# A change to a kernel

A Trainium2 kernel in raw Bass. Each change is traced through the code before it is run; then its result is given, and at the end why.

## The inputs

From the reference program:

~~~python
D_MODEL = 1024
BATCH = 1
SEQ = 1024
DEPTH = 1
DEC_BATCH = 8
DEC_SEQ = 1
PAST_LEN = 1024
PAGE_SIZE = 128
N_META = 16
N_HEADS = 8
HEAD_DIM = 64
ATTN_DIM = N_HEADS * HEAD_DIM
IDX_HEADS = 4
IDX_DIM = 64
IDX_SCALE = (IDX_HEADS * IDX_DIM) ** -0.5
TOPK_MAX = 256
CONV_DIM = 512
CONV_WIDTH = 3
D_FF = 2816
FFN_CONV_WIDTH = 3
ROPE_THETA = 10000.0
EPS = 1e-6
Q_BLOCK = 128
IN_SIZES = (ATTN_DIM, ATTN_DIM, ATTN_DIM, IDX_HEADS * IDX_DIM, IDX_DIM, IDX_HEADS,
            CONV_DIM, CONV_DIM, CONV_DIM, D_MODEL, D_MODEL)
IN_COLS = sum(IN_SIZES)
kernel_name = 'hybrid_dsa_shortconv_decode_step'
_drawn_inputs = setup_inputs
def setup_inputs(seed: int = 0) -> dict:
    key = jax.random.key(seed)
    ks = jax.random.split(key, 24)
    n_pages = PAST_LEN // PAGE_SIZE
    n_phys = (DEC_BATCH * n_pages * 5) // 4
    nrm = lambda k, shape, scale=1.0: jax.random.normal(k, shape, jnp.float32) * scale
    page_table = jax.random.permutation(ks[7], n_phys)[:DEC_BATCH * n_pages].reshape(DEC_BATCH, n_pages).astype(jnp.int32)
    return {
        'x_prompt': nrm(ks[0], (BATCH, SEQ, D_MODEL)),
        'x_sample': nrm(ks[1], (DEC_BATCH, DEC_SEQ, D_MODEL)),
        'cache_k': nrm(ks[2], (DEPTH, n_phys, PAGE_SIZE, N_HEADS, HEAD_DIM)),
        'cache_v': nrm(ks[3], (DEPTH, n_phys, PAGE_SIZE, N_HEADS, HEAD_DIM)),
        'cache_kidx': nrm(ks[4], (DEPTH, n_phys, PAGE_SIZE, IDX_DIM)),
        'state_conv': nrm(ks[5], (DEPTH, DEC_BATCH, CONV_WIDTH - 1, CONV_DIM)),
        'state_ffn_conv': nrm(ks[6], (DEPTH, DEC_BATCH, FFN_CONV_WIDTH - 1, D_FF)),
        'page_table': page_table,
        'meta_tokens': nrm(ks[8], (N_META, D_MODEL)),
        'attn_norm_w': 1.0 + nrm(ks[9], (DEPTH, D_MODEL), 0.01),
        'w_in': nrm(ks[10], (DEPTH, D_MODEL, IN_COLS), D_MODEL ** -0.5),
        'q_norm_w': 1.0 + nrm(ks[11], (DEPTH, HEAD_DIM), 0.01),
        'k_norm_w': 1.0 + nrm(ks[12], (DEPTH, HEAD_DIM), 0.01),
        'conv_w': nrm(ks[13], (DEPTH, CONV_WIDTH, CONV_DIM), CONV_WIDTH ** -0.5),
        'w_o_attn': nrm(ks[14], (DEPTH, ATTN_DIM, D_MODEL), ATTN_DIM ** -0.5),
        'w_o_conv': nrm(ks[15], (DEPTH, CONV_DIM, D_MODEL), CONV_DIM ** -0.5),
        'w_merge': nrm(ks[16], (DEPTH, D_MODEL, D_MODEL), D_MODEL ** -0.5),
        'ffn_norm_w': 1.0 + nrm(ks[17], (DEPTH, D_MODEL), 0.01),
        'w_up': nrm(ks[18], (DEPTH, D_MODEL, 2 * D_FF), D_MODEL ** -0.5),
        'ffn_conv_w': nrm(ks[19], (DEPTH, FFN_CONV_WIDTH, D_FF), FFN_CONV_WIDTH ** -0.5),
        'ffn_conv_b': nrm(ks[20], (DEPTH, D_FF), 0.01),
        'w_down': nrm(ks[21], (DEPTH, D_FF, D_MODEL), D_FF ** -0.5),
    }
def setup_inputs(seed=0):
    import zlib
    import numpy as np
    out = dict(_drawn_inputs(seed))
    spreads = {}
    factors = {'attn_norm_w': 4.272,
     'q_norm_w': 64.0,
     'k_norm_w': 38.898,
     'ffn_norm_w': 33.674,
     'ffn_conv_b': 45.814,
     'cache_k': 3.222,
     'cache_v': 3.324,
     'cache_kidx': 3.5}
    for name, (base, spread) in spreads.items():
        noise = np.random.default_rng([zlib.crc32(name.encode()), seed]).standard_normal(out[name].shape)
        drawn = base * np.exp(spread * noise) if base else spread * noise
        out[name] = __import__('jax').numpy.asarray(drawn.astype(out[name].dtype))
    for name, factor in factors.items():
        out[name] = (out[name] * factor).astype(out[name].dtype)
    return out
~~~

## The kernel

This version passes the check below. Parts that the changes do not touch are left out, as marked.

~~~python
from contextlib import ExitStack
import numpy as np
import concourse.bass as bass
from concourse import mybir
F32 = mybir.dt.float32
F32R = mybir.dt.float32r
I32 = mybir.dt.int32
ALU = mybir.AluOpType
ACT = mybir.ActivationFunctionType
AX = mybir.AxisListType
ds = bass.ds
P = 128
D = 1024
KD = D // P
NMETA = 16
TPR = 1040
NS = 8
T = TPR + NS
CH = 352
NCH = 3
TP = CH * NCH
C0 = 10
CW = 346
# ... lines 24 to 27 left out
NH, HD = 8, 64
IH = 4
NB = 9
LR = 24
PAGES = 8
PAST = PAGES * P
# ... lines 34 to 37 left out
NEG = -1.0e30
TAKEN = -3.0e38
N_KI, N_QI, N_G0, N_KQ, N_V, N_CONV, N_GATE, N_O, N_MERGE, N_UP = 0, 1, 3, 5, 13, 17, 29, 43, 51, 59
N_TILES = N_UP + 2 * NF
C_ID, C_ONES, C_CM, C_E24, C_OH, C_BD, C_NM, C_DIAG, C_ZP, C_ROWP, C_EPS, C_CM8 = (
    0, 128, 256, 384, 448, 456, 968, 992, 1000, 1032, 1033, 1034)
C_SEL = C_CM8 + 32
C_END = C_SEL + 128
W_AN, W_FN, W_QK, W_CW, W_CS, W_FW, W_FB, W_FS = 0, 8, 16, 24, 36, 100, 166, 188
W_END = W_FS + NF * 16
S_W = [P * (b + 1) for b in range(8)] + [TP]
S_OFF = {}
_o = 0
for _b in range(2, NB):
    S_OFF[_b] = _o
    _o += S_W[_b]
S_TOTAL = _o
ROWS = [P] * 8 + [LR]
# ... lines 56 to 62 left out
def build(nc, io):
    ctx = ExitStack()
    with ctx:
        base = -(-nc.sbuf_base // 32) * 32
        arena = ctx.enter_context(nc.sbuf_tensor("arena", [P, (nc.sbuf_usable_end - base) // 4 - 16], F32))
        def at(name, shape, off, dt=F32):
            n = 4
            for s in shape[1:]:
                n *= s
            assert base + off + n <= nc.sbuf_usable_end, (name, off, n)
            return nc.alloc_sbuf_tensor_at(name, shape, dt, offset=base + off)
        R = 4 * TP
        WRAW = [at(f"WRAW{b}", [P, KD, P], 4096 * b) for b in range(2)]
# ... lines 76 to 80 left out
        QKT = at("QKT", [P, 8, TP], o1)
# ... lines 82 to 88 left out
        S = at("S", [P, S_TOTAL], o3)
# ... lines 90 to 93 left out
        EV = [at(f"EV{b}", [P, TP], o4 + b * R) for b in range(2)]
# ... lines 95 to 101 left out
        RD = at("RD", [32, 1024], o2 + 2 * R)
# ... lines 103 to 112 left out
        CB = at("CB", [P, TP], o5)
        U = at("U", [P, TP + 2], o5 + R)
        TC = [at(f"TC{j}", [P, TP], o5 + 2 * R + 64 + j * R) for j in range(3)]
        o7 = 134080
        XH = at("XH", [P, KD, TP], o7, F32R)
        XL = at("XL", [P, KD, TP], o7 + 8 * R, F32R)
        oc = o7 + 16 * R
        CK = at("CK", [P, C_END], oc)
        WV = at("WV", [P, W_END], oc + 4800)
# ... lines 122 to 126 left out
        SM = at("SM", [P, 64], om + 1472)
# ... lines 128 to 134 left out
        HQ = [at(f"HQ{b}", [P, NB * P], oh[b], F32R) for b in range(2)]
        HKH = [at(f"HKH{b}", [P, TP], oh[b] + 4608, F32R) for b in range(2)]
        HKL = [at(f"HKL{b}", [P, TP], oh[b] + 4608 + R, F32R) for b in range(2)]
        LD = at("LD", [P, PAGES, NS, NH], om + 1984)
# ... lines 139 to 145 stand in the diff
        GLAST = at("GLAST", [P, TP], 183232)
# ... lines 147 to 154 stand in the diff
        COH = at("COH", [P, 4, TP], o2, F32R)
        COL = at("COL", [P, 4, TP], o2 + 4 * R, F32R)
        og = o2 + 8 * R
        SGA = [at(f"SGA{b}", [P, TP], og + b * R) for b in range(2)]
        SGC = [at(f"SGC{b}", [P, TP], og + (2 + b) * R) for b in range(2)]
        MT = [at(f"MT{b}", [P, TP], og + (4 + b) * R) for b in range(2)]
        CRAW = [at(f"CRAW{b}", [P, TP], 115584 + b * R) for b in range(4)]
# ... lines 162 to 180 left out
        PS = [ctx.enter_context(nc.psum_tensor(f"PS{b}", [P, NCH, 512], F32)) for b in range(2)]
        PXX = ctx.enter_context(nc.psum_tensor("PX", [P, 2, 512], F32))
        PX = [PXX[:, b, :] for b in range(2)]
# ... lines 184 to 186 left out
        ps_all = [t[:, :, 0:CH] for t in PS]
        ps_c = [t[:, :, 0:CW] for t in PS]
        ps_y = [t[:, :, 0:YW] for t in PS]
        EARLY = (ACC, ROT2[1])
        def v3(ap):
            return ap.rearrange("p (c t) -> p c t", c=NCH)
        ident = CK[:, C_ID:C_ID + P]
# ... lines 194 to 196 left out
        gates_d = nc.dram_tensor("gates", (16, P, TP), F32, kind="Internal").ap()
        q_d = nc.dram_tensor("decode_q", (1, NS * 512), F32, kind="Internal").ap()
        conv_d = nc.dram_tensor("convout", (4, P, TP), F32, kind="Internal").ap()
        def sem(name):
            return ctx.enter_context(nc.semaphore(name))
# ... lines 202 to 205 left out
        ps_free = [sem(f"ps_free{b}") for b in range(2)]
# ... lines 207 to 212 left out
        r_ev, r_rot, r_cos, r_out, r_ms, r_rt, r_rc, r_bc, r_nrm = (
            sem(s) for s in ("r_ev", "r_rot", "r_cos", "r_out", "r_ms", "r_rt", "r_rc", "r_bc", "r_nrm"))
        act_step, dve_step, pool_step = sem("act_step"), sem("dve_step"), sem("pool_step")
# ... lines 216 to 218 left out
        qz_c, kip_t, kip_c, di_mm, di_relu, zz_c, wds_c, ds_mm, s8_c = (
            sem(s) for s in ("qz_c", "kip_t", "kip_c", "di_mm", "di_relu", "zz_c", "wds_c", "ds_mm", "s8_c"))
        v_t, v_c = sem("v_t"), sem("v_c")
        c_u, c_t, c_out = sem("c_u"), sem("c_t"), sem("c_out")
        c_dma = sem("c_dma")
        g_dma = [sem(f"g_dma{b}") for b in range(2)]
        ki_raw = sem("ki_raw")
        g_last, v_low, d_z = sem("g_last"), sem("v_low"), sem("d_z")
        held = sem("held")
        out_done, k_saved, ki_saved, v_saved = (sem(s) for s in ("out_done", "k_saved", "ki_saved", "v_saved"))
        q_t, q_c, q_dma, qb_in, qa_c, v_high = (
            sem(s) for s in ("q_t", "q_c", "q_dma", "qb_in", "qa_c", "v_high"))
        ring_in = [[sem(f"ring_in{b}{h}") for h in range(2)] for b in range(2)]
        qb_odd = sem("qb_odd")
        k_prod, k_red = sem("k_prod"), sem("k_red")
        hd_hi, hd_lo, a_vl, a_qk, a_lg, a_max, a_nm, a_exp, a_rc, a_tm, a_ta, a_pv, a_o = (
            sem(s) for s in ("hd_hi", "hd_lo", "a_vl", "a_qk", "a_lg", "a_max", "a_nm", "a_exp", "a_rc", "a_tm", "a_ta", "a_pv", "a_o"))
        d_l, d_p, d_exp, d_t, d_c, d_o, d_at, at_t, at_h, at_l = (
            sem(s) for s in ("d_l", "d_p", "d_exp", "d_t", "d_c", "d_o", "d_at", "at_t", "at_h", "at_l"))
        co_in = [sem(f"co_in{b}") for b in range(4)]
        co_h, co_l, co_lp = sem("co_h"), sem("co_l"), sem("co_lp")
        sg_in = [sem(f"sg_in{b}") for b in range(2)]
# ... lines 241 to 247 left out
        HEAD_1, HEAD_0 = (1, 2, 3), (8, 10, 12)
        FREE = 2
        NU = len(UNITS)
        KT_N = [-(-S_W[b] // P) for b in range(NB)]
        BATCHES = []
# ... lines 253 to 273 left out
        def _(sp):
# ... lines 275 to 349 left out
            def value_pages(s, b, wait=None):
                for p in range(PAGES):
# ... lines 352 to 354 left out
                    sp.dma_start(RING[b][:, p, :],
                                 io["cache_v"][ds(page, 1), :, :].rearrange("a p d -> p (a d)")).then_inc(ring_in[b][p // 4], 16)
            for b in range(2):
                value_pages(b, b)
            with sp.Fori(1, NS // 2) as i:
                for b in range(2):
                    value_pages(2 * i + b, b, lambda h: sp.wait_ge(a_pv, NU * (i - 1) + 8 * b + 4 * h + 6 + FREE))
# ... lines 362 to 368 stand in the diff
            sp.wait_ge(a_o, 4 * NU + FREE)
            sp.wait_ge(g_dma[0], 112)
            sp.wait_ge(g_dma[1], 128)
            sp.wait_ge(g_last, 16)
            def load_next(n, b, k):
                sp.wait_ge(w_lo[b], k)
                load(n, b)
# ... lines 376 to 383 stand in the diff
            with sp.Fori(1, 4) as i:
                for a in range(2):
                    out_tiles(2 * i, a, False)
                    load_next(N_O + 2 + 2 * i + a, 1 - a, 22 + i + a)
# ... lines 388 to 416 left out
            sp.wait_ge(ki_saved, 16)
# ... lines 418 to 424 stand in the diff
                if extra:
                    extra()
# ... lines 427 to 433 stand in the diff
                    if c == 1 and mid1:
                        mid1()
                last.then_inc(mm[b], 1)
# ... lines 437 to 490 left out
            def decode_scores(s):
                pe.wait_ge(kip_c, s + 1)
                for par in range(2):
                    last = nc.tensor.matmul(PS[par][0:32, 2, :], QZ[par * HD:(par + 1) * HD, s, :],
# ... lines 495 to 502 stand in the diff
            for b in range(2, NB):
                for h in range(IH):
                    if u < 2:
                        pe.wait_ge(ps_free[u], 3 - u)
# ... lines 507 to 586 left out
            def turn_queries():
                pe.wait_ge(r_nrm, 1)
                for j in range(4):
# ... lines 590 to 596 stand in the diff
                    turn_queries()
                if j == 2:
# ... lines 599 to 608 stand in the diff
                b, e = UNITS[u]
                if u % NB == 0:
                    pe.wait_ge(hd_lo, 6 * i + 3 * e + 3)
                pe.wait_ge(a_max, NU * i + u - 1 + FREE)
                if S_W[b] > 1024:
                    pe.wait_ge(a_o, NU * i + u - 3 + FREE)
                pe.sem_inc(held, 1)
                for c0 in range(0, S_W[b], 512):
                    w = min(512, S_W[b] - c0)
                    for p, keys in enumerate((HKH, HKL)):
                        last = nc.tensor.matmul(PS[u % 2][:, c0 // 512, 0:w], HQ[e][:, b * P:(b + 1) * P],
                                                keys[e][:, c0:c0 + w], start=(p == 0), stop=(p == 1))
                last.then_inc(a_qk, 1)
# ... lines 622 to 633 left out
            def pv(u, i, extra=None):
# ... lines 635 to 648 left out
                if extra:
                    last = extra(u, i) or last
                last.then_inc(a_pv, 1)
            def attend(i, last, extra=None):
                def more(u):
                    return u < NU or not last
# ... lines 655 to 698 stand in the diff
                if u < 2:
                    return nc.tensor.matmul(px_dec[h][0:64, :], PTN[:, :], VT[0:LR, 8, cols], start=True, stop=True) if i == 3 else None
                pe.wait_ge(v_low, 2 * PAGES * i + k - h + 2)
                for x in range(2):
                    q = k - h + x
                    for y, v in enumerate((VH[q % 8][:, cols], RINGL[q // 8][:, q % 8, cols])):
                        last = nc.tensor.matmul(px_dec[h], PZ[:, q % 8, :], v, start=(x == 0 and y == 0), stop=(x == 1 and y == 1))
                return last
            pe.sem_inc(a_pv, FREE)
# ... lines 708 to 713 stand in the diff
                attend(i, i == 3, decode_values)
            def out_part(b, q):
                for c in range(NCH):
                    for kk in range(4):
                        xh, xl = ((AH, AL), (COH, COL))[q]
# ... lines 719 to 822 left out
        def _(act):
# ... lines 824 to 833 left out
            def norm_squares(src, k, sq, acc, r):
                if k >= 3:
                    act.wait_ge(n_acc, (KD - 1) * r + k - 2)
                dst = acc if k == 0 else sq[k % 2]
# ... lines 838 to 849 left out
            for k in range(KD):
                act.wait_ge(x_in[k], 16)
                norm_squares(XT, k, EV, ACC, 0)
            hi(1, 0)
            act.wait_ge(const_in, 16)
            norm_rest(ROT + EV, 0)
# ... lines 856 to 864 stand in the diff
            qzf = QZ[:, :, :].rearrange("p s c -> p (s c)")
            def query_heads(t, b):
                act.wait_ge(i_out, t + 2)
                for e in range(2):
                    rows = slice(e * HD, (e + 1) * HD)
                    nc.scalar.copy(QS[2 * t + e][rows, 0:TP], EV[b][rows, :]).then_inc(i_hi, 1)
# ... lines 871 to 969 left out
            for c, src in enumerate((PX[0][0:16, 0:CH], PX[1][0:16, 0:CH], PX[0][32:48, 0:CH])):
                nc.scalar.activation(RS[:, c * CH:(c + 1) * CH], src, ACT.Sqrt, bias=eps[0:16, :],
                                     scale=1.0 / HD).then_inc(r_rt, 1)
# ... lines 973 to 991 left out
            def conv(i, first):
                for a in range(2):
                    j = 2 * i + a
                    for q in range(3):
# ... lines 996 to 999 left out
                        if q == 2:
                            act.wait_ge(c_u, j + 1)
# ... lines 1002 to 1008 stand in the diff
                                nc.scalar.activation(TC[w][:, TPR:T], WV[:, ds(W_CS + 16 * j + 8 * w, 8)], ACT.Copy,
                                                     scale=WV[:, ds(W_CW + 3 * j + w, 1)])
                            nc.scalar.copy(UT[:, ds(j, 1), :].rearrange("p a t -> p (a t)"), U[:, TPR:TPR + 10]).then_inc(c_t, 1)
                            if j == 0:
                                act.wait_ge(q_t, 1)
                                nc.scalar.copy(QTOK[:, :], PX[1][0:32, :]).then_inc(q_c, 1)
                                act.wait_ge(q_c, 1)
                                act.dma_start(q_d.rearrange("a (s d) -> (a s) d", s=NS), QTOK[NMETA:NMETA + NS, :]).then_inc(q_dma, 16)
                        act.wait_ge(mm[b], k + 1)
                        if not (first and a == 0):
                            if q < 2:
                                act.wait_ge(c_u, j)
# ... lines 1021 to 1027 stand in the diff
            act.dma_start(io["o_u"], UT[:, :, :]).then_inc(out_done, 16)
            act.wait_ge(c_u, 4)
            def gate(b, k, i, hk, dst=None, done=None):
                if hk is not None:
                    hi(1 - b, hk)
                act.wait_ge(mm[b], k + 1)
# ... lines 1034 to 1042 stand in the diff
                    act.sem_inc(held, 1)
                copy_part(i, e, part)
            def copy_part(i, e, part):
                rows = slice(e * HD, (e + 1) * HD)
# ... lines 1047 to 1067 left out
            gate(0, 20, 6, 20)
            hi(0, 21)
            act.wait_ge(k_red, KLAST_HIGH + 1)
            act.wait_ge(r_nrm, 9)
# ... lines 1072 to 1086 stand in the diff
                for t, k0, nk in BATCHES[u]:
                    act.wait_ge(a_tm, NBAT * (i + 1) + t + 1)
                    act.wait_ge(a_pv, NU * i + u - 1 + FREE)
                    _t_copy(nc.scalar.copy, PTB[u % 2], PX[t % 2], k0, nk, S_W[b], ROWS[b], a_ta)
            def expo(u, i):
                u, i = unit(u, i)
                b, e = UNITS[u]
                act.wait_ge(a_nm, NU * i + u + 1)
# ... lines 1095 to 1111 stand in the diff
                if q >= 8:
                    act.wait_ge(a_pv, NU * i + q - 4 + FREE)
                elif not (isinstance(i, int) and i == 0):
                    act.wait_ge(a_pv, NU * (i - 1) + q + 12 + FREE)
                nc.scalar.copy(VH[q % 8][:, :], RING[q // 8][:, q % 8, :]).then_inc(v_high, 1)
            def attend(i, last):
                for u in range(NU):
                    if u + 2 < NU or not last:
# ... lines 1120 to 1133 stand in the diff
                        nc.scalar.copy(VLAST[:, :], VT[0:32, 8, ds(i * P, P)]).then_inc(a_vl, 1)
                    if u in HEAD_0 and not last:
                        head_part(i + 1, 0, HEAD_0.index(u))
            act.sem_inc(a_ta, FREE)
            expo(0, 0)
# ... lines 1139 to 1145 stand in the diff
            with act.Fori(1, 3) as i:
                attend(i, False)
            attend(3, True)
            act.wait_ge(a_pv, 4 * NU + FREE)
            hi(1, 21)
            act.wait_ge(a_o, 4 * NU + FREE)
            act.wait_ge(k_saved, 16)
# ... lines 1153 to 1159 stand in the diff
                nc.scalar.copy(AH[:, :, t * P:t * P + w],
                               at_banks[t % 4][:, :].rearrange("p (j t) -> p j t", j=4)[:, :, 0:w]).then_inc(at_h, 1)
            act.wait_ge(d_at, 1)
            nc.scalar.copy(AH[:, :, TPR:T], PS[0][:, 1, 0:32].rearrange("p (j t) -> p j t", j=4)).then_inc(at_h, 1)
            nc.scalar.mul(AH[:, :, T:TP], CK[:, 0:32].rearrange("p (j t) -> p j t", j=4), 0.0).then_inc(at_h, 1)
# ... lines 1165 to 1177 left out
            nc.scalar.activation(RB[:, :].rearrange("p (c t) -> p c t", c=NCH), ps_c[0], ACT.Sqrt, bias=eps,
                                 scale=1.0 / D).then_inc(n_rt, 1)
            K0 = N_UP // 2
            def gate_half(i, a, first):
# ... lines 1182 to 1186 left out
                nc.scalar.activation(TG[a][:, :], G[a][:, Y0 - 2:NC - 2], ACT.Copy,
                                     scale=WV[:, ds(W_FW + 3 * f, 1)]).then_inc(f_t0, 1)
# ... lines 1189 to 1218 left out
        def _(pool):
# ... lines 1220 to 1254 left out
            lo(0, 8)
            lo(1, 8)
# ... lines 1257 to 1263 stand in the diff
                    st = 1 + 2 * j
                    for q in range(3):
# ... lines 1266 to 1268 left out
                        lo(1 - b, k if b == 0 else k + 1)
                        if q == 1:
# ... lines 1271 to 1286 stand in the diff
                rows, other = slice(e * HD, (e + 1) * HD), slice((1 - e) * HD, (2 - e) * HD)
                pool.wait_ge(hd_hi, 6 * i + 3 * e + 1 + part)
                pool.sem_inc(held, 1)
                if part == 0:
                    nc.gpsimd.tensor_tensor(HQ[e][other, 0:TP], QKT[rows, ds(4 + i, 1), :].rearrange("p a t -> p (a t)"),
                                            HQ[e][rows, 0:TP].bitcast(F32), ALU.subtract).then_inc(hd_lo, 1)
                else:
                    half = part - 1
                    nc.gpsimd.tensor_tensor(HKL[e][half * HD:(half + 1) * HD, :],
                                            QKT[rows, ds(i, 1), :].rearrange("p a t -> p (a t)"),
                                            HKH[e][rows, :].bitcast(F32), ALU.subtract).then_inc(hd_lo, 1)
                pool.wait_ge(hd_lo, 6 * i + 3 * e + 1 + part)
                pool.sem_inc(held, 1)
            def value_low(q, i):
                pool.wait_ge(v_high, 2 * PAGES * i + q + 1)
                pool.sem_inc(held, 1)
                nc.gpsimd.tensor_tensor(RINGL[q // 8][:, q % 8, :], RING[q // 8][:, q % 8, :],
                                        VH[q % 8][:, :].bitcast(F32), ALU.subtract).then_inc(v_low, 1)
                pool.wait_ge(v_low, 2 * PAGES * i + q + 1)
                pool.sem_inc(held, 1)
            def attend(i, last):
                for u in range(NU):
# ... lines 1309 to 1316 stand in the diff
                for g in range(g0, g1):
                    s, c = g // PAGES, g // 2 % 4
                    if g % PAGES == 0:
                        pool.wait_ge((qb_in, qb_odd)[s % 2], 16 * (s // 2 + 1))
                    if g % 2 == 0:
                        pool.wait_ge(ring_in[c // 2][c % 2], 32 * (g // 8 + 1))
# ... lines 1323 to 1344 stand in the diff
                lo(n % 2, n // 2)
# ... lines 1346 to 1368 left out
        def _(dve):
# ... lines 1370 to 1489 left out
            def topk(blocks, between={}, pages={}):
                last = {}
                for turn in range(TOPK // 8):
# ... lines 1493 to 1496 left out
                    for what in range(2):
                        if 2 * turn + what in pages:
                            reduce_pages(*pages[2 * turn + what])
                        for x, b in enumerate(blocks):
# ... lines 1501 to 1503 left out
                            if what == 0:
                                ins = nc.vector.max(M8[x][0:ROWS[b], :], s)
                            else:
                                ins = nc.vector.match_replace(s, M8[x][0:ROWS[b], :], s, TAKEN)
# ... lines 1508 to 1513 left out
            topk([5, 4], {0: 2, 3: 3, 6: 4, 10: 5, 13: 6, 16: 7}, {52 + x: (x, x + 1) for x in range(12)})
# ... lines 1515 to 1523 stand in the diff
                r, w = ROWS[b], S_W[b]
                dve.wait_ge(a_qk, NU * i + u + 1)
                before = BATCHES[(u - 2) % NU][-1][0] + 1
# ... lines 1527 to 1541 left out
            def out(u, i):
# ... lines 1543 to 1548 left out
                ins = nc.vector.tensor_scalar(AT[0:r, b, ds(i * P + e * HD, HD)], px_out[u % 2][0:r, :],
                                              SM[0:r, 36 + u:37 + u], None, ALU.mult)
                od = OD[:, (u % 2) * 256:(u % 2 + 1) * 256]
                if u >= 2:
                    of_sample = CK[:, ds(C_OH + 2 * i + (u - 2) // PAGES, 1)]
                    if isinstance(i, int) and i == 0 and u < 4:
                        ins = nc.vector.tensor_scalar(od, px_dec[u % 2], of_sample, None, ALU.mult)
                    else:
                        dve.wait_ge(a_o, NU * i + u - 1 + FREE)
                        ins = nc.vector.scalar_tensor_tensor(out=od, in0=px_dec[u % 2], scalar=of_sample, in1=od,
                                                             op0=ALU.mult, op1=ALU.add)
                elif isinstance(i, int) and i == 3:
                    dve.wait_ge(a_o, NU * i + u - 1 + FREE)
                    ins = nc.vector.tensor_tensor(od[0:64, :], od[0:64, :], px_dec[u % 2][0:64, :], ALU.add)
                ins.then_inc(a_o, 1)
            def attend(i, last):
                for u in range(NU):
                    if u + 2 < NU or not last:
                        logits(u + 2, i)
# ... lines 1568 to 1577 stand in the diff
                    dve.wait_ge(d_c, 2 * g + 2)
                    pages = slice(4 * g, 4 * g + 4)
                    nc.vector.tensor_tensor(PZ[:, pages, 64:P], PX[g][:, 0:256].rearrange("p (a c) -> p a c", a=4),
                                            PZ[:, pages, 0:64].bitcast(F32), ALU.subtract).then_inc(d_z, 1)
            def decode_max():
                dve.wait_ge(d_l, 1)
                step(nc.vector.reduce_max(SM[0:64, 54:55], PS[1][0:64, :, :].rearrange("p c t -> p (c t)")[:, 0:PAST + LR], AX.X))
# ... lines 1585 to 1591 stand in the diff
            with dve.Fori(1, 3) as i:
                attend(i, False)
            attend(3, True)
            dve.wait_ge(d_exp, 1)
            dve.wait_ge(d_c, 4)
            step(nc.vector.reciprocal(SM[:, 58:59], SM[:, 57:58]))
            dve.wait_ge(a_o, 4 * NU + FREE)
            for h in range(2):
                cols = slice(h * 256, (h + 1) * 256)
                nc.vector.scalar_tensor_tensor(out=OD[:, cols], in0=OD[:, cols], scalar=SM[:, 58:59],
                                               in1=CK[:, C_BD + h * 256:C_BD + (h + 1) * 256],
# ... lines 1603 to 1609 stand in the diff
                nc.vector.tensor_tensor(AL[:, :, t * P:t * P + w], at_banks[t % 4][:, :].rearrange("p (j t) -> p j t", j=4)[:, :, 0:w],
                                        AH[:, :, t * P:t * P + w].bitcast(F32), ALU.subtract).then_inc(at_l, 1)
            dve.wait_ge(at_h, NB + 2)
            step(nc.vector.tensor_tensor(AL[:, :, TPR:T], PS[0][:, 1, 0:32].rearrange("p (j t) -> p j t", j=4),
# ... lines 1614 to 1773 left out
    qk = np.stack([np.tile(np.asarray(k_norm_w)[0], 2)] * 4 + [np.tile(np.asarray(q_norm_w)[0], 2)] * 4, axis=1)
# ... lines 1775 to 1802 left out
    kk = r["o_k"].transpose(2, 1, 0).reshape(TP, NH, HD)
# ... lines 1804 to 1811 left out
~~~

## The check

Each version is built for the chip and then run in the instruction-level simulator with its race detector on. The run must end, and the outputs must be finite and agree with the reference within bounds. A version can fail by a data race, a semaphore race, a deadlock, NaN or inf, wrong values, a read of memory that it has not written, or a refusal by the build. The simulator fills memory that was never written with NaN and refuses most reads of bytes that still belong to an earlier tile.

## Change 1, to the kernel above

~~~diff
--- before.py
+++ after.py
@@ -139,7 +139,7 @@
         QTOK = at("QTOK", [32, 512], om + 1984)
         KR = [at(f"KR{r}", [P, 512], 110592 + 2048 * r) for r in range(8)]
         VLAST = at("VLAST", [32, P], 132736)
-        QA = at("QA", [P, 4, 64], 16384)
+        QA = at("QA", [P, 4, 64], 116736)
         RING = [at(f"RING{b}", [P, PAGES, 512], 133824 + 16384 * b) for b in range(2)]
         QB = [at(f"QB{b}", [P, 512], 97920 + 2048 * b) for b in range(2)]
         AT = at("AT", [P, NB, 512], 183232)
@@ -147,8 +147,8 @@
         RINGL = [at(f"RINGL{b}", [P, PAGES, 512], 133824 + 16384 * b, F32R) for b in range(2)]
         PZ = at("PZ", [P, PAGES, P], 166592, F32R)
         VH = [at(f"VH{r}", [P, 512], o, F32R) for r, o in enumerate([170688 + 2048 * r for r in range(6)] + [13056, 21888])]
-        PD = at("PD", [64, TP], 17408)
-        PTN = at("PTN", [LR, 64], 21632)
+        PD = at("PD", [64, TP], 110592)
+        PTN = at("PTN", [LR, 64], 117760)
         OD = at("OD", [P, 512], 17408)
         AH = at("AH", [P, 4, TP], o1, F32R)
         AL = at("AL", [P, 4, TP], o1 + 4 * R, F32R)
@@ -362,7 +362,7 @@
             sp.wait_ge(c_dma, 64)
             sp.wait_ge(a_qk, 3 * NU + NB)
             for j in range(4):
-                sp.dma_start(CRAW[j][:, :], conv_d[j, :, :]).then_inc(co_in[j], 16)
+                sp.dma_start(CRAW[j][:, C0:T], conv_d[j, :, C0:T]).then_inc(co_in[j], 16)
             sp.wait_ge(a_qk, 4 * NU)
             load(N_O, 1)
             load(N_O + 1, 0)
@@ -376,8 +376,8 @@
             def out_tiles(m, a, first):
                 if not first:
                     sp.wait_ge(o_mix, m + a - 1)
-                sp.dma_start(SGA[a][:, :], gates_d[ds(m + a, 1), :, :].rearrange("a p t -> p (a t)")).then_inc(sg_in[a], 16)
-                sp.dma_start(SGC[a][:, :], gates_d[ds(m + a + 8, 1), :, :].rearrange("a p t -> p (a t)")).then_inc(sg_in[a], 16)
+                sp.dma_start(SGA[a][:, C0:T], gates_d[ds(m + a, 1), :, C0:T].rearrange("a p t -> p (a t)")).then_inc(sg_in[a], 16)
+                sp.dma_start(SGC[a][:, C0:T], gates_d[ds(m + a + 8, 1), :, C0:T].rearrange("a p t -> p (a t)")).then_inc(sg_in[a], 16)
             for a in range(2):
                 out_tiles(0, a, True)
                 load_next(N_O + 2 + a, 1 - a, 22 + a)
@@ -418,7 +418,7 @@
             sp.wait_ge(v_saved, 32)
         @block.tensor
         def _(pe):
-            def proj(b, k, xh, xl, mid=None, extra=None, kn=KD, mid1=None):
+            def proj(b, k, xh, xl, mid=None, extra=None, kn=KD, mid1=None, t0=0, n=CH):
                 pe.wait_ge(w_lo[b], k + 1)
                 if not (isinstance(k, int) and k == 0):
                     pe.wait_ge(ps_free[b], k)
@@ -427,7 +427,7 @@
                 for c in range(NCH):
                     for kk in range(kn):
                         for p, (w, x) in enumerate(((WHI, xh), (WHI, xl), (WLO, xh))):
-                            last = nc.tensor.matmul(PS[b][:, c, 0:CH], w[b][:, kk, :], x[:, kk, c * CH:(c + 1) * CH],
+                            last = nc.tensor.matmul(PS[b][:, c, 0:n], w[b][:, kk, :], x[:, kk, t0 + c * n:t0 + (c + 1) * n],
                                                     start=(kk == 0 and p == 0), stop=(kk == kn - 1 and p == 2))
                     if c == 0 and mid:
                         mid()
@@ -495,8 +495,8 @@
                                             KIP[s % 2][par * HD:(par + 1) * HD, :, :].rearrange("p q t -> p (q t)"),
                                             start=(s == 0), stop=(s == NS - 1))
                 last.then_inc(di_mm, 1)
-            proj(1, 1, XH, XL)
-            proj(0, 2, XH, XL)
+            proj(1, 1, XH, XL, t0=C0, n=CW)
+            proj(0, 2, XH, XL, t0=C0, n=CW)
             pe.wait_ge(i_lo, 6)
             pe.wait_ge(qs_pad, 4)
             u = 0
@@ -590,7 +590,7 @@
                     last = nc.tensor.transpose(PX[1][0:32, j * P:(j + 1) * P], QKT[:, 4 + j, 8 * P:8 * P + 32], ident)
                 last.then_inc(q_t, 1)
             for j in range(12):
-                proj(1 - j % 2, 8 + (j + 1) // 2, XH, XL)
+                proj(1 - j % 2, 8 + (j + 1) // 2, XH, XL, t0=C0, n=CW)
                 if j == 0:
                     spread_rms(8)
                 if j == 1:
@@ -599,10 +599,39 @@
                     pe.wait_ge(q_c, 1)
                 if 2 <= j < 10:
                     spread_rms(j - 2)
-            with pe.Fori(1, 8) as i:
-                proj(1, 13 + i, XH, XL)
-                proj(0, 14 + i, XH, XL)
-            pe.wait_ge(ps_free[1], 21)
+            def decode_logits():
+                pe.wait_ge(k_red, NS * PAGES)
+                pe.wait_ge(s8_c, 2)
+                pe.wait_ge(ps_free[1], 21)
+                pe.wait_ge(qa_c, 8)
+                for p in range(PAGES):
+                    dst = PS[1][0:64, p // 4, (p % 4) * P:(p % 4 + 1) * P]
+                    nc.tensor.matmul(dst, CK[0:LR, C_E24:C_E24 + 64], S[0:LR, S_OFF[8] + p * P:S_OFF[8] + (p + 1) * P],
+                                     start=True, stop=False)
+                    nc.tensor.matmul(dst, LD[:, p, :, :].rearrange("p s h -> p (s h)"), ident, start=False, stop=True)
+                new = PS[1][0:64, 2, 0:LR]
+                nc.tensor.matmul(new, CK[0:LR, C_E24:C_E24 + 64],
+                                 S[0:LR, S_OFF[8] + PAST:S_OFF[8] + PAST + 1].to_broadcast([LR, LR]), start=True, stop=False)
+                nc.tensor.matmul(new, CK[0:64, C_ID:C_ID + 64], CK[0:64, C_NM:C_NM + LR], start=False, stop=False)
+                for j in range(4):
+                    last = nc.tensor.matmul(new, QA[:, j, :], QKT[:, j, 8 * P:8 * P + LR], start=False, stop=(j == 3))
+                last.then_inc(d_l, 1)
+            def decode_turn():
+                pe.wait_ge(r_nrm, 9)
+                pe.wait_ge(d_exp, 1)
+                for g in range(2):
+                    for p in range(4 * g, 4 * g + 4):
+                        last = nc.tensor.transpose(PX[g][:, (p % 4) * 64:(p % 4 + 1) * 64], PD[:, p * P:(p + 1) * P],
+                                                   CK[0:64, C_ID:C_ID + 64])
+                    if g == 1:
+                        last = nc.tensor.transpose(PX[1][0:LR, 256:320], PD[:, 8 * P:8 * P + LR], CK[0:64, C_ID:C_ID + 64])
+                    last.then_inc(d_t, 1)
+            with pe.Fori(1, 7) as i:
+                proj(1, 13 + i, XH, XL, t0=C0, n=CW)
+                proj(0, 14 + i, XH, XL, t0=C0, n=CW)
+            proj(1, 20, XH, XL, t0=C0, n=CW)
+            proj(0, 21, XH, XL, t0=C0, n=CW, mid1=decode_logits)
+            decode_turn()
             pe.wait_ge(ps_free[0], 22)
             def qk(u, i):
                 u, i = unit(u, i)
@@ -655,44 +684,9 @@
                 for u in range(NU):
                     if more(u + 1):
                         turn(u + 1, i)
-                    decode = u == 0 and i == 0
-                    if decode:
-                        decode_logits()
-                    elif more(u + 3):
+                    if more(u + 3):
                         qk(u + 3, i)
                     pv(u, i, extra)
-                    if decode:
-                        pe.wait_ge(d_exp, 1)
-                        qk(u + 3, i)
-                        decode_turn()
-            def decode_logits():
-                pe.wait_ge(k_red, NS * PAGES)
-                pe.wait_ge(a_max, 2 + FREE)
-                pe.wait_ge(qa_c, 8)
-                for p in range(PAGES):
-                    dst = PS[1][0:64, p // 4, (p % 4) * P:(p % 4 + 1) * P]
-                    nc.tensor.matmul(dst, CK[0:LR, C_E24:C_E24 + 64], S[0:LR, S_OFF[8] + p * P:S_OFF[8] + (p + 1) * P],
-                                     start=True, stop=False)
-                    nc.tensor.matmul(dst, LD[:, p, :, :].rearrange("p s h -> p (s h)"), ident, start=False, stop=True)
-                new = PS[1][0:64, 2, 0:LR]
-                nc.tensor.matmul(new, CK[0:LR, C_E24:C_E24 + 64],
-                                 S[0:LR, S_OFF[8] + PAST:S_OFF[8] + PAST + 1].to_broadcast([LR, LR]), start=True, stop=False)
-                nc.tensor.matmul(new, CK[0:64, C_ID:C_ID + 64], CK[0:64, C_NM:C_NM + LR], start=False, stop=False)
-                for j in range(4):
-                    last = nc.tensor.matmul(new, QA[:, j, :], QKT[:, j, 8 * P:8 * P + LR], start=False, stop=(j == 3))
-                last.then_inc(d_l, 1)
-            def decode_turn():
-                n = sum(len(m) for m in BATCHES[0:2])
-                pe.wait_ge(a_ta, n + FREE)
-                for g in range(2):
-                    for p in range(4 * g, 4 * g + 4):
-                        last = nc.tensor.transpose(PX[g][:, (p % 4) * 64:(p % 4 + 1) * 64], PD[:, p * P:(p + 1) * P],
-                                                   CK[0:64, C_ID:C_ID + 64])
-                    if g == 1:
-                        last = nc.tensor.transpose(PX[1][0:LR, 256:320], PD[:, 8 * P:8 * P + LR], CK[0:64, C_ID:C_ID + 64])
-                    last.then_inc(d_t, 1)
-                pe.wait_ge(d_c, 4)
-                pe.wait_ge(d_z, 2)
             def decode_values(u, i):
                 h, k = u % 2, u - 2
                 cols = slice(h * 256, (h + 1) * 256)
@@ -708,6 +702,8 @@
             pe.sem_inc(a_tm, NBAT)
             qk(0, 0)
             qk(1, 0)
+            pe.wait_ge(d_c, 4)
+            pe.wait_ge(d_z, 2)
             turn(0, 0)
             qk(2, 0)
             for i in range(4):
@@ -856,9 +852,9 @@
             def early_gate(b, k):
                 act.wait_ge(mm[b], k + 1)
                 dst = EARLY[1 - b]
-                nc.scalar.activation(v3(dst[:, :]), ps_all[b], ACT.Sigmoid).then_inc(ps_free[b], 1)
+                nc.scalar.activation(v3(dst[:, C0:T]), ps_c[b], ACT.Sigmoid).then_inc(ps_free[b], 1)
                 act.wait_ge(ps_free[b], k + 1)
-                act.dma_start(gates_d[1 - b, :, :], dst[:, :]).then_inc(g_dma[b], 16)
+                act.dma_start(gates_d[1 - b, :, C0:T], dst[:, C0:T]).then_inc(g_dma[b], 16)
             def swap(dst, src, done):
                 for q in range(4):
                     nc.scalar.copy(dst[32 * q:32 * q + 32, :], src[32 * (q ^ 1):32 * (q ^ 1) + 32, :]).then_inc(done, 1)
@@ -1002,7 +998,7 @@
                             if not (first and a == 0):
                                 act.wait_ge(c_dma, 16 * j)
                             for w in range(3):
-                                nc.scalar.activation(TC[w][:, :], U[:, w:w + TP], ACT.Copy,
+                                nc.scalar.activation(TC[w][:, C0:T], U[:, C0 + w:T + w], ACT.Copy,
                                                      scale=WV[:, ds(W_CW + 3 * j + w, 1)]).then_inc(c_t, 1)
                             act.wait_ge(c_t, 4 * j + 3)
                             for w in range(2):
@@ -1021,7 +1017,7 @@
                             else:
                                 act.wait_ge(c_out, j)
                         dst = (EV[0], EV[1], CB)[q]
-                        nc.scalar.copy(v3(dst[:, :]), ps_all[b]).then_inc(ps_free[b], 1)
+                        nc.scalar.copy(v3(dst[:, C0:T]), ps_c[b]).then_inc(ps_free[b], 1)
             for i in range(2):
                 conv(i, i == 0)
             act.wait_ge(c_t, 16)
@@ -1034,9 +1030,9 @@
                 if dst is None:
                     dst = EV[b]
                     act.wait_ge(g_dma[b], 16 * i)
-                nc.scalar.activation(v3(dst[:, :]), ps_all[b], ACT.Sigmoid).then_inc(ps_free[b], 1)
+                nc.scalar.activation(v3(dst[:, C0:T]), ps_c[b], ACT.Sigmoid).then_inc(ps_free[b], 1)
                 act.wait_ge(ps_free[b], k + 1)
-                act.dma_start(gates_d[ds(2 * i + (1 - b), 1), :, :].rearrange("a p t -> p (a t)"), dst[:, :]).then_inc(done or g_dma[b], 16)
+                act.dma_start(gates_d[ds(2 * i + (1 - b), 1), :, C0:T].rearrange("a p t -> p (a t)"), dst[:, C0:T]).then_inc(done or g_dma[b], 16)
             def head_part(i, e, part):
                 if part == 0:
                     act.wait_ge(a_qk, NU * i + 1 if e else NU * i - NB)
@@ -1072,15 +1068,29 @@
             nc.scalar.mul(HQ[0][:, TP:NB * P], CK[:, 0:NB * P - TP], 0.0)
             for part in range(3):
                 copy_part(0, 0, part)
-            gate(1, 20, 7, None)
-            gate(0, 21, 7, None, GLAST, g_last)
             def queries_apart():
-                nc.scalar.mul(HQ[1][:, TP:NB * P], CK[:, 0:NB * P - TP], 0.0)
+                act.wait_ge(k_red, NS * PAGES)
                 step(nc.scalar.mul(QA[:, :, :].rearrange("p j c -> p (j c)"), CK[:, 0:256], 0.0))
                 for j in range(4):
                     for e in range(2):
                         nc.scalar.copy(QA[e * HD:(e + 1) * HD, j, 2 * j + e:2 * j + e + 57:8],
                                        QKT[e * HD:(e + 1) * HD, 4 + j, TPR:T]).then_inc(qa_c, 1)
+            def decode_expo():
+                act.wait_ge(d_p, 1)
+                nc.scalar.activation(PD[:, 0:PAST + LR], PS[1][0:64, :, :].rearrange("p c t -> p (c t)")[:, 0:PAST + LR], ACT.Exp,
+                                     bias=SM[0:64, 56:57], scale=HD ** -0.5, accum_out=SM[0:64, 57:58]).then_inc(d_exp, 1)
+            def decode_evac():
+                act.wait_ge(d_exp, 1)
+                nc.scalar.copy(SM[64:P, 57:58], SM[0:64, 57:58]).then_inc(d_c, 1)
+                for g in range(2):
+                    act.wait_ge(d_t, g + 1)
+                    nc.scalar.copy(PZ[:, 4 * g:4 * g + 4, 0:64], PX[g][:, 0:256].rearrange("p (a c) -> p a c", a=4)).then_inc(d_c, 1)
+                nc.scalar.copy(PTN[:, :], PX[1][0:LR, 256:320]).then_inc(d_c, 1)
+            gate(1, 20, 7, None)
+            queries_apart()
+            decode_expo()
+            gate(0, 21, 7, None, GLAST, g_last)
+            decode_evac()
             def t_evac(u, i):
                 u, i = unit(u, i)
                 b, e = UNITS[u]
@@ -1095,17 +1105,6 @@
                 nc.scalar.activation(PB[u % 2][0:ROWS[b], 0:S_W[b]], PB[u % 2][0:ROWS[b], 0:S_W[b]], ACT.Exp,
                                      bias=SM[0:ROWS[b], 18 + u:19 + u], scale=HD ** -0.5,
                                      accum_out=SM[0:ROWS[b], 36 + u:37 + u]).then_inc(a_exp, 1)
-            def decode_expo():
-                act.wait_ge(d_p, 1)
-                nc.scalar.activation(PD[:, 0:PAST + LR], PS[1][0:64, :, :].rearrange("p c t -> p (c t)")[:, 0:PAST + LR], ACT.Exp,
-                                     bias=SM[0:64, 56:57], scale=HD ** -0.5, accum_out=SM[0:64, 57:58]).then_inc(d_exp, 1)
-            def decode_evac():
-                act.wait_ge(d_exp, 1)
-                nc.scalar.copy(SM[64:P, 57:58], SM[0:64, 57:58]).then_inc(d_c, 1)
-                for g in range(2):
-                    act.wait_ge(d_t, g + 1)
-                    nc.scalar.copy(PZ[:, 4 * g:4 * g + 4, 0:64], PX[g][:, 0:256].rearrange("p (a c) -> p a c", a=4)).then_inc(d_c, 1)
-                nc.scalar.copy(PTN[:, :], PX[1][0:LR, 256:320]).then_inc(d_c, 1)
             def value_high(q, i):
                 if q % 4 == 0:
                     act.wait_ge(ring_in[q // 8][q % 8 // 4], 32 * PAGES + 64 * (i + 1))
@@ -1120,14 +1119,16 @@
                         expo(u + 2, i)
                     if u + 1 < NU or not last:
                         t_evac(u + 1, i)
-                    if isinstance(i, int) and i == 0 and u == 0:
-                        decode_expo()
-                        decode_evac()
                     q, later = pages_ahead(u, last)
                     if q is not None:
                         value_high(q, i + later)
-                    if u in HEAD_1:
-                        head_part(i, 1, HEAD_1.index(u))
+                    if isinstance(i, int) and i == 0:
+                        if u in HEAD_1:
+                            head_part(i, 1, HEAD_1.index(u))
+                    elif u == 0:
+                        head_part(i, 1, 2)
+                    if u >= 16 and not last:
+                        head_part(i + 1, 1, u - 16)
                     if u == 4:
                         act.wait_ge(a_pv, NU * i + FREE)
                         act.sem_inc(held, 1)
@@ -1139,7 +1140,7 @@
             expo(1, 0)
             act.wait_ge(g_dma[1], 128)
             t_evac(0, 0)
-            queries_apart()
+            nc.scalar.mul(HQ[1][:, TP:NB * P], CK[:, 0:NB * P - TP], 0.0)
             for q in range(3):
                 value_high(q, 0)
             attend(0, False)
@@ -1153,7 +1154,7 @@
             act.wait_ge(v_saved, 32)
             for j in range(4):
                 act.wait_ge(co_in[j], 16)
-                nc.scalar.copy(COH[:, j, :], CRAW[j][:, :]).then_inc(co_h, 1)
+                nc.scalar.copy(COH[:, j, C0:T], CRAW[j][:, C0:T]).then_inc(co_h, 1)
             for t in range(NB):
                 act.wait_ge(at_t, t + 1)
                 w = P if t < 8 else NMETA
@@ -1257,7 +1258,7 @@
             pool.wait_ge(ds_mm, 1)
             pool.wait_ge(ki_saved, 16)
             pool.wait_ge(r_rc, 4)
-            nc.gpsimd.memset(U[:, 0:2], 0.0).then_inc(pool_step, 1)
+            nc.gpsimd.memset(U[:, C0:C0 + 2], 0.0).then_inc(pool_step, 1)
             for i in range(2):
                 for a in range(2):
                     j = 2 * i + a
@@ -1271,16 +1272,16 @@
                             pool.wait_ge(ps_free[b], k + 1)
                             if j >= 1:
                                 pool.wait_ge(c_t, 4 * j)
-                            nc.gpsimd.tensor_tensor(U[:, 2:TP + 2], EV[0][:, :], EV[1][:, :], ALU.mult).then_inc(c_u, 1)
+                            nc.gpsimd.tensor_tensor(U[:, C0 + 2:T + 2], EV[0][:, C0:T], EV[1][:, C0:T], ALU.mult).then_inc(c_u, 1)
                     pool.wait_ge(c_t, 4 * j + 4)
-                    nc.gpsimd.tensor_tensor(TC[0][:, :], TC[0][:, :], TC[1][:, :], ALU.add).then_inc(pool_step, 1)
+                    nc.gpsimd.tensor_tensor(TC[0][:, C0:T], TC[0][:, C0:T], TC[1][:, C0:T], ALU.add).then_inc(pool_step, 1)
                     pool.wait_ge(pool_step, st + 1)
-                    nc.gpsimd.tensor_tensor(TC[0][:, :], TC[0][:, :], TC[2][:, :], ALU.add).then_inc(pool_step, 1)
+                    nc.gpsimd.tensor_tensor(TC[0][:, C0:T], TC[0][:, C0:T], TC[2][:, C0:T], ALU.add).then_inc(pool_step, 1)
                     pool.wait_ge(pool_step, st + 2)
                     pool.wait_ge(ps_free[b], k + 1)
-                    nc.gpsimd.tensor_tensor(TC[0][:, :], TC[0][:, :], CB[:, :], ALU.mult).then_inc(c_out, 1)
+                    nc.gpsimd.tensor_tensor(TC[0][:, C0:T], TC[0][:, C0:T], CB[:, C0:T], ALU.mult).then_inc(c_out, 1)
                     pool.wait_ge(c_out, j + 1)
-                    pool.dma_start(conv_d[j, :, :], TC[0][:, :]).then_inc(c_dma, 16)
+                    pool.dma_start(conv_d[j, :, C0:T], TC[0][:, C0:T]).then_inc(c_dma, 16)
             pool.wait_ge(r_nrm, 9)
             pool.dma_start(io["o_k"], QKT[:, 0:4, :]).then_inc(k_saved, 16)
             def head_low(i, e, part):
@@ -1309,8 +1310,13 @@
                     q, later = pages_ahead(u, last)
                     if q is not None:
                         value_low(q, i + later)
-                    if u - 1 in HEAD_1:
-                        head_low(i, 1, HEAD_1.index(u - 1))
+                    if isinstance(i, int) and i == 0:
+                        if u - 1 in HEAD_1:
+                            head_low(i, 1, HEAD_1.index(u - 1))
+                    elif u < 2:
+                        head_low(i, 1, u + 1)
+                    if u == 17 and not last:
+                        head_low(i + 1, 1, 0)
                     if u - 1 in HEAD_0 and not last:
                         head_low(i + 1, 0, HEAD_0.index(u - 1))
             def key_products(g0, g1):
@@ -1323,22 +1329,24 @@
                     nc.gpsimd.tensor_tensor(KR[KSLOT[g]][:, :], KR[KSLOT[g]][:, :], QB[s % 2][:, :], ALU.mult).then_inc(k_prod, 1)
             lo(0, 15)
             g = 0
-            for n, pages in zip(range(N_GATE + 2, N_O), (2, 6, 6, 5, 6, 5, 6, 6, 5, 6, 5, 6)):
+            for n, pages in zip(range(N_GATE + 2, N_O), (2, 6, 6, 5, 6, 5, 6, 6, 5, 5, 4, 3)):
                 key_products(g, g + pages)
                 g += pages
                 lo(n % 2, n // 2)
+            key_products(g, NS * PAGES)
             pool.wait_ge(w_lo[0], 22)
             pool.wait_ge(k_prod, NS * PAGES)
             for part in range(3):
                 head_low(0, 0, part)
             for q in range(3):
                 value_low(q, 0)
-            with pool.Fori(0, 3) as i:
+            attend(0, False)
+            with pool.Fori(1, 3) as i:
                 attend(i, False)
             attend(3, True)
             lo(1, 21)
             pool.wait_ge(co_h, 3)
-            nc.gpsimd.tensor_tensor(COL[:, 2, :], CRAW[2][:, :], COH[:, 2, :].bitcast(F32), ALU.subtract).then_inc(co_lp, 1)
+            nc.gpsimd.tensor_tensor(COL[:, 2, C0:T], CRAW[2][:, C0:T], COH[:, 2, C0:T].bitcast(F32), ALU.subtract).then_inc(co_lp, 1)
             pool.wait_ge(d_at, 1)
             lo(0, 22)
             for n in range(N_O + 2, N_UP + 1):
@@ -1515,9 +1523,11 @@
             rest = [x for x in range(64) if x % 5 != 4]
             topk([8], {}, {x: (12 + n, 13 + n) for n, x in enumerate(rest)})
             reduce_pages(12 + len(rest), NS * PAGES)
-            for b in range(2, NB):
+            for b in (8, 2, 3, 4, 5, 6, 7):
                 s = S[0:ROWS[b], S_OFF[b]:S_OFF[b] + S_W[b]]
-                nc.vector.tensor_scalar(s, s, 0.5 * TAKEN, NEG, ALU.is_gt, ALU.mult)
+                ins = nc.vector.tensor_scalar(s, s, 0.5 * TAKEN, NEG, ALU.is_gt, ALU.mult)
+                if b == 8:
+                    ins.then_inc(s8_c, 1)
             def logits(u, i):
                 u, i = unit(u, i)
                 b, e = UNITS[u]
@@ -1568,10 +1578,7 @@
                     if u >= 1:
                         out(u - 1, i)
                     if isinstance(i, int) and i == 0 and u == 0:
-                        decode_max()
                         dve.wait_ge(g_last, 16)
-                    if isinstance(i, int) and i == 0 and u == 1:
-                        decode_lows()
                 out(NU - 1, i)
             def decode_lows():
                 for g in range(2):
@@ -1585,7 +1592,9 @@
                 nc.vector.tensor_scalar(SM[0:64, 56:57], SM[0:64, 54:55], -(HD ** -0.5), None, ALU.mult).then_inc(d_p, 1)
             for s, n in ((a_max, FREE), (a_o, FREE)):
                 dve.sem_inc(s, n)
+            decode_max()
             logits(0, 0)
+            decode_lows()
             dve.wait_ge(g_dma[0], 112)
             logits(1, 0)
             attend(0, False)
@@ -1603,7 +1612,7 @@
                                                op0=ALU.mult, op1=ALU.mult).then_inc(d_o, 1)
             for j in (0, 1, 3):
                 dve.wait_ge(co_h, j + 1)
-                nc.vector.tensor_tensor(COL[:, j, :], CRAW[j][:, :], COH[:, j, :].bitcast(F32), ALU.subtract).then_inc(co_l, 1)
+                nc.vector.tensor_tensor(COL[:, j, C0:T], CRAW[j][:, C0:T], COH[:, j, C0:T].bitcast(F32), ALU.subtract).then_inc(co_l, 1)
             for t in range(NB):
                 dve.wait_ge(at_h, t + 1)
                 w = P if t < 8 else NMETA
~~~

### Trace

1. Hunks, in order.
- QA moves 16384 → 116736, PD 17408 → 110592, PTN 21632 → 117760.
- The CRAW, SGA and SGC loads shrink to columns C0:T.
- `proj` gains `t0`, `n`; the gate and conv tiles use 346 columns from 10.
- `decode_logits` and `decode_turn` move out of `attend`, into `proj(0, 21)` and after it. New waits are `s8_c` 2, `ps_free[1]` 21 and `r_nrm` 9. The PE waits on `d_c`, `d_z` move before `turn(0, 0)`.
- ACT: `ps_c` in gates and conv; `queries_apart` and `decode_expo` move between the last gates, `decode_evac` after them; the HQ[1] pad stays after `t_evac(0, 0)`; head 1 parts 0 and 1 move to u=16, 17 of the previous trip.
- Pool: the same columns, matching `head_low` moves, trip 0 unrolled, page counts changed.
- DVE: block 8 masked first with an `s8_c` increment; `decode_max` and `decode_lows` around `logits(0, 0)`; COL narrowed.

2. Column arithmetic. C0 + 3·346 = 1048 = T, so `x[:, kk, t0 + c * n:...]` ends at T. `v3(dst[:, C0:T])` splits 1038 into 3×346, matching `ps_c`. One bank holds 512 fp32, so 346 fits.
Are the right tiles narrowed? `proj(1, 1)`, `proj(0, 2)` are tiles 3 and 4, the two early gates, read by `early_gate`. The j loop gives k=8 on b=1 through k=14 on b=0, tiles 17 to 28, the conv tiles. `Fori(1, 7)` gives tiles 29 to 40, and the two explicit calls give 41 and 42. None is lost, and QI and V keep 352.

3. Conv edge. U is zeroed at 10:12 and filled at 12:1050. `TC[w][:, C0:T]` reads `U[:, C0 + w:T + w]`, all written. Columns 10 and 11 now take zero where u[8], u[9] stood. Do outputs need them? Prompt tokens start at NMETA = 16 and the FFN conv reaches two back, to 14; column 12 already reads u[10]. The error stays in columns 10 and 11. UT reads `U[:, TPR:TPR + 10]`, inside the written range.
Readers of SGA, SGC, COH and COL in the output phase are left out. `ps_c[0]` in the later norm shows that phase working on the same 1038 columns.

4. New addresses. KR covers 110592..126976. PD is 110592..114816 (slots 0 to 2), QA 116736..117760 and PTN 117760..118016 (slot 3). Is any page still live there? `queries_apart` begins with `act.wait_ge(k_red, NS * PAGES)`, that is 64, all reductions. PD is written after `d_p`, PTN after `d_t`, both later.
PTN lives until trip 3, when `decode_values` reads it at u=0 and 1. CRAW[0] starts at 115584 and overlaps it. SP waits `a_qk` ≥ 3·18+9 = 63, the increment of `qk(8, 3)`, issued in PE's turn u=5 after `pv(1, 3)`. The Trainium skill's TensorE page says matmuls complete in program order, so the PTN reads are over. That same CRAW load, under a wait that covers only head 0's last QK, also shows that no PB or PTB buffer may live above 115584. The offsets `oh` are left out.

5. PE to ACT to DVE handshake around tile 42. PE finishes `proj(1, 20)`, mm[1]=21. Inside `proj(0, 21)` after c=1 it waits `k_red` 64, `s8_c` 2, `ps_free[1]` 21, `qa_c` 8. ACT: `gate(1, 20, ...)` waits mm[1] 21 and frees PS[1]; then `queries_apart` gives 8 increments; then `decode_expo` waits `d_p`. DVE: masks, both `sem_inc`s, `decode_max` waits `d_l`. PE gives `d_l`, DVE gives `d_p`, ACT gives `d_exp`. PE meanwhile does c=2 in PS[0], other banks than PS[1]. ACT's `gate(0, 21, ...)` waits mm[0] 22, which PE gives without needing `d_exp`. No cycle.
The first `s8_c` increment is in left-out lines; the wait for 2 fits one earlier increment.

6. `k_red` 64 has to be reachable while PE sits in tile 42. Pool counts: 2+6+6+5+6+5+6+6+5+5+4+3 = 59, then `key_products(g, NS * PAGES)` does 59..63 after `lo(0, 21)`. Those need pages, each of whose slots is free once an earlier page is reduced, and 59 products precede `lo(0, 21)`. DVE reductions inside `topk([8])` need nothing from tile 42. The list `rest` has 52 entries, so pages 12..63 are all reduced there. It closes.

7. Block 8's mask now directly follows the last `match_replace` on block 8, since `reduce_pages(64, 64)` is empty. The Vector page warns that a same-engine read after write needs a semaphore or an intervening op. Formerly six other masks stood between. Whether `topk` ends with a wait is in left-out lines 1508 to 1513, so this stays a residual doubt and not a demonstrated fault.

8. `decode_turn`: waits `r_nrm` 9, so the RMS broadcasts have left PX, and `d_exp` 1. PX[0] is written, `d_t` 1, then PX[1], `d_t` 2. ACT copies PX[0] to PZ (`d_c` 2), then PX[1] (3) and PTN (4). DVE subtracts on PX[0] at `d_c` ≥ 2, while ACT is on the other bank, and on PX[1] only at 4. PE's `turn(0, 0)` comes after `d_c` 4 and `d_z` 2.
PZ, 166592..170688, overlaps XH's tail and XL's head; ACT writes it after mm[0] 22 in the last gate, the end of the last projection. `qk(1, 0)` overwrites PS[1] after PE's own `d_exp` wait, which follows DVE's read too.
DVE waits in `decode_lows` after `logits(0, 0)`; that needs `qk(0, 0)`, issued before PE's `d_z` wait. No circle.

9. Head 1 rotation. Trip 0, u=16: `head_part(1, 1, 0)` waits `a_qk` ≥ 19, that is `qk(0, 1)`, issued in PE turn 15 and needing `hd_lo` 9. ACT gave head 0 at u=8, 10, 12 and Pool follows at 9, 11, 13, so 9 is reached. Its `a_max` wait needs `logits(16, 0)`, DVE turn 14. ACT's `expo(0, 1)` just before needs the same QK anyway.
`qk(0, 1)` complete implies `qk(17, 0)` complete, so HQ[1], HKH[1], HKL[1] are free. ACT's order is parts 0, 1, then 2 at u=0; Pool's is part 0 at 17, then 1 and 2 at u=0, 1. Values of `hd_hi`: 10, 11, 12, each waited in that order. Middle trip: 16, 17, 18. Last trip: u=0 gives part 2, and `not last` stops a fourth pair. `qk(9, i)` waits `hd_lo` 6i+6, met.

10. Old bytes: OD at 17408 is first written at `out(2, 0)`, and PD no longer shares it. The HQ[1] pad stays at its old point, behind the `g_dma[1]` wait.

11. Weighing. No race, cycle or unwritten read follows from printed lines. The riskiest new access is PD/QA over the key ring, closed by `act.wait_ge(k_red, NS * PAGES)`, and next PTN beneath CRAW, closed by `a_qk` 63. Residual risk is block 8's adjacent mask and the unseen column ranges of the output phase. The forecast is that the version should pass.

Verdict before the run: it passes the check (chance of passing: 80 in 100).

### Result

The version passed the check. It also gave the right result on a Trainium2 chip.

## Why change 1 passed

A near version deadlocked:

~~~text
DeadlockException: Deadlock detected!
simulate(): machine quiescent with 7 timeline(s) still parked — deadlock:
  Core 0: PL waits for an instruction of its own.
  The program has branches, so an instruction said to be still to come may never run.
  Core 0: PL is stuck at I-10921 (EventSemaphore, just before kernel.py:1304): hd_lo (Sem204) is 4 and must be >= 5. PL I-10911 (TensorTensor, kernel.py:1296) adds 1 on each pass of its loop, and PL is stuck in that loop at I-10921; 7 more instructions would add to it.
[cut]
~~~

From that version to this one:

~~~diff
--- before.py
+++ after.py
@@ -1341,5 +1341,6 @@
             for q in range(3):
                 value_low(q, 0)
-            with pool.Fori(0, 3) as i:
+            attend(0, False)
+            with pool.Fori(1, 3) as i:
                 attend(i, False)
             attend(3, True)
~~~

The easiest place to break was the first trip of Pool's `attend`. Head 1's part 0 is handled there only under `if isinstance(i, int) and i == 0:`. The later trips expect it from the trip before, by `if u == 17 and not last: head_low(i + 1, 1, 0)`. A loop register is not a Python int, so the explicit `attend(0, False)` ahead of `with pool.Fori(1, 3) as i:` keeps the counts right.

The near version kept `with pool.Fori(0, 3) as i:`. Its traced body takes `elif u < 2: head_low(i, 1, u + 1)` on trip 0 as well. The three head-0 parts leave `hd_lo` at 3. Part 1 of head 1 then adds one, giving 4, and waits for 6·0 + 3·1 + 1 + 1 = 5. The message says exactly this: `hd_lo` is 4 and must be >= 5, with the TensorTensor and the wait both on PL. Nothing else adds the missing one.

In the passing version trip 0 runs parts 0, 1, 2 at u = 2, 3, 4 and waits for 4, 5, 6. ACT is unrolled the same way and supplies `hd_hi` 4, 5, 6 at u = 1, 2, 3. The rule comes from the code and the message: a branch on `isinstance(i, int)` is settled once, when the loop body is built.

The trace in hindsight. The forecast was right. Step 9 came closest: its counts for later trips hold on recount (`hd_hi` 10, 11, 12, then 16, 17, 18; `a_qk` 19; `hd_lo` 9). It began at "Trip 0, u=16" and did not check which branch trip 0 takes on Pool, or that head 1 there needs 4, 5, 6. Step 1 recorded "trip 0 unrolled" without asking why. Step 11 ranked the key ring memory as riskiest, while the near failure lay in the rotation of parts.

One remark in step 4 is too wide: the CRAW loads cover 115584 to 132480, so they say nothing of a PB or PTB buffer above 132480. Where PB and PTB lie in step 4, the first increment assumed in step 5, the doubt in step 7 and step 3's output readers rest on left-out lines. The check and the chip both returned right results, which makes a fault there unlikely without showing the left-out lines.

To carry over. When a stage is rotated into the previous trip and the first trip is told apart by `isinstance(i, int)`, check on every engine that trip 0 is called outside `Fori`, then count that trip's increments against its own waits.
